# A change to a kernel

A Trainium2 kernel in raw Bass. Each change is traced through the code before it is run; then its result is given, and at the end why.

## The inputs

From the reference program:

~~~python
D_MODEL = 1024
BATCH = 1
SEQ = 2048
DEPTH = 2
DEC_BATCH = 8
DEC_SEQ = 1
PAST_LEN = 4096
PAGE_SIZE = 128
N_EVEN = (DEPTH + 1) // 2
N_ODD = DEPTH // 2
D_MIX = D_MODEL
D_A = D_MIX // 2
HD_A = 64
H_A = D_A // HD_A
R_W = 64
R_A = 64
D_B = D_MIX - D_A
S5_GROUP = 16
G_B = D_B // S5_GROUP
P_B = 64
D_C = D_MIX // 2
HD_C = 64
H_C = D_C // HD_C
Q_BLOCK = 128
SB_BIAS_HI = 4.0
SB_BIAS_LO = 8.0
D_D = D_MIX - D_C
H_D = 4
DV_D = D_D // H_D
DK_D = DV_D // 2
R_G = 16
GLA_TAU = 16.0
GLA_CHUNK = 64
N_SHIFT = 3 * D_A + R_W + R_A
N_PROJ_E = N_SHIFT + D_A + 2 * D_B
N_PROJ_O = 4 * D_C + 2 * H_D * DK_D + D_D + R_G + D_D
DEEPNORM_ALPHA = (2.0 * DEPTH) ** 0.25
DEEPNORM_BETA = (8.0 * DEPTH) ** -0.25
LN_EPS = 1e-5
GN_EPS = 64e-5
RMS_EPS = 1e-5
kernel_name = 'hybrid_rwkv7_s5_stickbreak_gla_decode_step'
~~~

The reference program's inputs, by name, type and shape:

~~~text
x_prompt: float32 [1, 2048, 1024]
x_sample: float32 [8, 1, 1024]
state_rwkv: float32 [1, 8, 8, 64, 64]
state_shift: float32 [1, 8, 1664]
state_s5_re: float32 [1, 8, 32, 64]
state_s5_im: float32 [1, 8, 32, 64]
cache_k: float32 [1, 320, 128, 8, 64]
cache_v: float32 [1, 320, 128, 8, 64]
state_gla: float32 [1, 8, 4, 64, 128]
page_table: int32 [8, 32]
ln_g: float32 [2, 1024]
ln_b: float32 [2, 1024]
w_in_e: float32 [1, 1024, 3200]
mu_shift: float32 [1, 1664]
rwkv_w0: float32 [1, 512]
rwkv_w2: float32 [1, 64, 512]
rwkv_a0: float32 [1, 512]
rwkv_a2: float32 [1, 64, 512]
rwkv_k_k: float32 [1, 512]
rwkv_k_a: float32 [1, 512]
rwkv_r_k: float32 [1, 8, 64]
rwkv_gn_g: float32 [1, 512]
rwkv_gn_b: float32 [1, 512]
s5_lambda_re: float32 [1, 32, 64]
s5_lambda_im: float32 [1, 32, 64]
s5_log_dt: float32 [1, 32]
s5_b_re: float32 [1, 32, 64, 16]
s5_b_im: float32 [1, 32, 64, 16]
s5_c_re: float32 [1, 32, 16, 64]
s5_c_im: float32 [1, 32, 16, 64]
s5_d: float32 [1, 512]
s5_glu_w: float32 [1, 512, 512]
s5_glu_b: float32 [1, 512]
w_out_e: float32 [1, 1024, 1024]
w_in_o: float32 [1, 1024, 3600]
sb_bias: float32 [1, 8]
gla_alpha_w: float32 [1, 16, 256]
gla_alpha_b: float32 [1, 256]
gla_gn_g: float32 [1, 512]
w_out_o: float32 [1, 1024, 1024]
~~~

## The kernel

This version passes the check below. Parts that the changes do not touch are left out, as marked.

~~~python
from contextlib import ExitStack
import numpy as np
import concourse.bass as bass
from concourse import mybir
F32 = mybir.dt.float32
I32 = mybir.dt.int32
F32R = mybir.dt.float32r
ALU = mybir.AluOpType
ACT = mybir.ActivationFunctionType
AX = mybir.AxisListType
P = 128
D = 1024
KT = D // P
SEQ = 2048
NS = 8
COLS = SEQ + NS
TT = SEQ // P
CH = 64
NCH = SEQ // CH
PAGES = 32
BLK = 412
NBLK = -(-COLS // BLK)
# ... lines 23 to 47 left out
    def sb(self, name, shape, dt=F32):
        return self.ctx.enter_context(self.nc.sbuf_tensor(f"{self.name}_{name}", shape, dt))
# ... lines 50 to 58 left out
def low_part(eng, low, x, hi):
    return eng.tensor_tensor(low.bitcast(F32R), x, hi, ALU.subtract)
# ... lines 61 to 65 left out
def project_u(nc, x, w, out, out_s):
    W, NB = 512, 4
    with Stage(nc, "pu") as s:
        wr, wh, wl = (s.sb(n, [P, KT, W]) for n in ("w", "w_high", "w_low"))
# ... lines 70 to 73 left out
        w_in, x0_in = ([s.sem(f"{n}{k}") for k in range(KT)] for n in ("w_in", "x0_in"))
        x_in = [s.sem("x_in0"), s.sem("x_in1")]
        s_in, w_high, w_low, x0_high, x0_low, x_high, x_low, s_high, s_low, acc_done, acc_ev, o_st = (s.sem(n) for n in (
# ... lines 77 to 83 left out
        def _(sp):
            for k in range(KT):
                sp.dma_start(wr[:, k, :], w[:, k, :]).then_inc(w_in[k], 16)
# ... lines 87 to 96 left out
        def _(pool):
            for k in range(KT):
                pool.wait_ge(w_high, k + 1)
                low_part(pool, wl[:, k], wr[:, k], wh[:, k]).then_inc(w_low, 1)
            for b in (1, 2, 3):
                pool.wait_ge(x_high, b)
                low_part(pool, flat(xl, b % 2), flat(xr, b % 2), flat(xh, b % 2)).then_inc(x_low, 1)
        @block.vector
        def _(dve):
            for k in range(KT):
# ... lines 107 to 109 left out
                low_part(dve, xl[:, 0, k], xr[:, 0, k], xh[:, 0, k]).then_inc(x0_low, 1)
            for b in (1, 2, 3):
# ... lines 112 to 115 left out
                if b == 1:
# ... lines 117 to 119 left out
                    low_part(dve, sl[:, :, :], sr[:, :, :], sh[:, :, :]).then_inc(s_low, 1)
        @block.tensor
        def _(pe):
            part = lambda t, k, n: t[:, k, n * P:(n + 1) * P]
            for k in range(KT):
                pe.wait_ge(w_low, k + 1)
# ... lines 126 to 142 left out
            for k in range(KT):
                mm = product(pe, acc[0][0:NS, :], (sh[:, k, :], sl[:, k, :]), (wh[:, k], wl[:, k]), k == 0, k == KT - 1)
            mm.then_inc(acc_done, 1)
        @block.scalar
        def _(act):
            for k in range(KT):
                act.wait_ge(w_in[k], 16)
                act.copy(wh[:, k].bitcast(F32R), wr[:, k]).then_inc(w_high, 1)
            for i in range(4 * NB + 1):
                b, n = divmod(i, 4)
                rows = P if b < NB else NS
# ... lines 154 to 156 left out
                act.copy(ot[0:rows, n, :], acc[b % 2 * 4 + n][0:rows, :]).then_inc(acc_ev, 1)
                act.wait_ge(acc_ev, i + 1)
                dst = out[n, :, cols(b)] if b < NB else out_s
                act.dma_start(dst, ot[0:rows, n, :]).then_inc(slot[n], 16)
            for n in range(4):
                act.wait_ge(slot[n], 16 * (NB + (n == 0)))
class Tail:
    W2, NB = 256, SEQ // 256
    def __init__(self, nc, name, even, src, w, x_res, gain, shift, const, y_tok, xT_out):
        self.even, self.src, self.w, self.x_res, self.gain, self.shift = even, src, w, x_res, gain, shift
# ... lines 167 to 173 stand in the diff
            self.g, self.b = sb("gain", [P, D]), sb("shift", [P, D])
            self.st, self.mv, self.sd = two("stats", [P, 2, 6]), two("mean_var", [P, 2]), two("std", [P, 2])
            self.gate, self.rs = two("gate", [P, 4, self.W2]), sb("rstd", [P, 4, self.W2])
            self.ones, self.eps, self.leps = sb("ones", [P, P]), sb("eps", [P, 1]), sb("ln_eps", [P, 1])
            if even:
                self.gate_b, self.bonus, self.yb = (two(n, [P, 4, self.W2]) for n in ("gate_b", "bonus", "yb"))
                self.sig, self.gw, self.gb = sb("sig", [P, 4, self.W2]), sb("glu_w", [P, 4, 512]), sb("glu_b", [P, 4])
                self.pr, self.idt, self.yT = sb("prm", [P, 4, 10]), sb("ident", [P, P]), two("yT", [P, KT, P])
# ... lines 182 to 185 left out
            self.pb = [s.ps(f"part{n}", [P, 512]) for n in range(3)]
            self.w_in = [s.sem(f"w_in{k}") for k in range(KT)]
            self.w_low = [s.sem("w_low_even"), s.sem("w_low_odd")]
            self.CST_B = 48 if even else 16
            self.cst_b = s.sem("cst_b")
            (self.w_high, self.cst, self.lnc, self.eset, self.p_pe, self.p_ev, self.silu, self.sq, self.sig_ok, self.half,
             self.rstd, self.own, self.cat_ok, self.c_high, self.c_low, self.acc_pe, self.acc_ev, self.var, self.std0,
             self.std, self.y_ok, self.tr_pe, self.yT_ok) = (s.sem(n) for n in (
                 "w_high", "cst", "lnc", "eset", "p_pe", "p_ev", "silu", "sq", "sig", "half", "rstd", "own", "cat_ok",
# ... lines 195 to 197 left out
            self.UNITS = 6 if even else 2
# ... lines 199 to 208 left out
    def rows(self, t):
        return P if t < TT else NS
    def loaded(self, b):
        return 16 * sum((8 if n < self.NB else 5) if self.even else 3 for n in range(b % 2, b + 1, 2))
    def flat(self, t, w):
        return t[:, :, 0:w]
    def sync(self, sp):
        def load(b):
            q, c, w = b % 2, self.cols(b), self.width(b)
            def get(dst, src):
                sp.dma_start(dst, src).then_inc(self.b_in[q], 16)
# ... lines 220 to 223 left out
            if self.even:
                y_a, bonus, gate_a, y_b, gate_b = self.src
                get(self.cb[q][:, 0:4, 0:w], y_a[:, :, c])
                get(self.gate[q][:, :, 0:w], tiles(gate_a))
# ... lines 228 to 236 left out
            else:
                cat, o_d, gate = self.src
                get(self.cb[q][:, 4:8, 0:w], tiles(o_d))
# ... lines 240 to 248 stand in the diff
            sp.dma_start(self.xr[t % 2][0:self.rows(t), :], self.x_res[t * P:t * P + self.rows(t), :]
                         ).then_inc(self.r_in[t % 2], 16)
        sp.dma_start(self.ones[:, :], self.const["bones"] if self.even else self.const["all_ones"]).then_inc(self.cst, 16)
        load(0)
        if not self.even:
            maps = [(self.gn[:, :], self.const["gla_gn"])]
        else:
            maps = [(self.gw[:, :, :], self.const["glu_w"]), (self.gb[:, :], self.const["glu_b"]),
# ... lines 257 to 268 stand in the diff
        residual(0)
        residual(1)
        for b in range(self.NB):
# ... lines 272 to 276 left out
    def tensor(self, pe):
        def part(b, n, ready, step):
# ... lines 279 to 282 left out
        def sums(b, n, x, i):
# ... lines 284 to 287 left out
            part(b, n, None, step)
        def front(b):
            q, w = b % 2, self.width(b)
            if not self.even:
# ... lines 292 to 297 left out
            if b == 0:
                pe.wait_ge(self.cst_b, self.CST_B)
# ... lines 300 to 308 left out
        def back(b):
            if b == 0:
                pe.wait_ge(self.cst, 16)
            pe.wait_ge(self.sq, b + 1)
            for i in (0, 1):
                sums(b, self.UNITS - 2 + i, self.rs, i)
        def tile(t, halves=(0, 1)):
            h, r = t % 2, slice(0, self.rows(t))
            pe.wait_ge(self.c_low, t + 1)
            if t == 0 and 0 in halves:
                for k in range(KT):
                    pe.wait_ge(self.w_low[k % 2], k // 2 + 1)
# ... lines 321 to 325 left out
            for q in halves if t else ():
# ... lines 327 to 329 left out
                for k in range(KT):
                    mm = product(pe, self.acc[u % 3][r, :], (self.ch[h][:, k, r], self.cl[h][:, k, r]),
                                 (self.wh[:, k, c], self.wl[:, k, c]), k == 0, k == KT - 1)
                mm.then_inc(self.acc_pe, 1)
        def turned(t):
            if not self.even or t < 0:
                return
            h, n = t % 2, self.rows(t)
# ... lines 338 to 342 left out
            for k in range(KT):
                mm = pe.transpose(self.tr[:, k // 4, (k % 4) * P:(k % 4) * P + n], self.y[h][0:n, k * P:(k + 1) * P],
                                  self.idt[0:n, 0:n])
            mm.then_inc(self.tr_pe, 1)
        front(0)
        back(0)
        for b in range(self.NB):
            front(b + 1)
            tile(2 * b, (0,))
            back(b + 1)
# ... lines 353 to 356 left out
        tile(TT)
        turned(TT - 1)
        turned(TT)
# ... lines 360 to 374 stand in the diff
            low(t)
    def scalar(self, act):
        def weights(k):
# ... lines 378 to 388 stand in the diff
            if b:
                act.wait_ge(self.cat_ok, b)
            part = self.cb[q][:, 0:4, 0:w] if self.even else self.cb[q][:, 4:8, 0:w]
            act.activation(self.rs[:, :, 0:w], part, ACT.Square).then_inc(self.sq, 1)
            if self.even:
                for n in range(4):
                    u = 6 * b + 2 + n // 2
                    act.wait_ge(self.p_pe, u + 1)
                    o = act.activation(self.sig[:, n, 0:w], self.pb[u % 3][:, n % 2 * w:(n % 2 + 1) * w], ACT.Sigmoid,
                                       bias=self.gb[:, n:n + 1])
                    o.then_inc(self.p_ev if n % 2 else self.sig_ok, 1)
        def back(b):
            w = self.width(b)
            act.preload_act_table_set(LN_EXP)
            for i in (0, 1):
                u = (b + 1) * self.UNITS - 2 + i
                act.wait_ge(self.p_pe, u + 1)
                act.activation(self.rs[:, 2 * i:2 * i + 2, 0:w],
                               self.pb[u % 3][:, 0:2 * w].rearrange("p (k c) -> p k c", k=2), ACT.Ln,
# ... lines 408 to 413 stand in the diff
                act.preload_act_table_set(LN_EXP)
            act.wait_ge(self.var, t + 1)
            act.activation(self.sd[h][r, 0:1], self.mv[h][r, 1:2], ACT.Ln, bias=self.leps[r, 0:1]).then_inc(self.std0, 1)
            act.wait_ge(self.std0, t + 1)
            act.activation(self.sd[h][r, 1:2], self.sd[h][r, 0:1], ACT.Exp, scale=-0.5).then_inc(self.std, 1)
        def put(t):
            h, n = t % 2, self.rows(t)
            act.wait_ge(self.y_ok, t + 1)
            act.dma_start(self.y_tok[t * P:t * P + n, :], self.y[h][0:n, :]).then_inc(self.y_st[h], 16)
        def put_turned(t):
            h, n = t % 2, self.rows(t)
            if not self.even:
# ... lines 426 to 428 left out
                act.wait_ge(self.yT_st[h], 16 * (t // 2))
            act.copy(self.yT[h][:, :, 0:n], self.tr[:, :, :].rearrange("p q (k c) -> p (q k) c", c=P)[:, :, 0:n]
                     ).then_inc(self.yT_ok, 1)
# ... lines 432 to 442 stand in the diff
            if b:
                norm(2 * b - 1)
            front(b + 1)
            if b:
                put(2 * b - 1)
            back(b + 1)
# ... lines 449 to 459 left out
        for h in (0, 1):
            act.wait_ge(self.y_st[h], 16 * (TT // 2 + 1 - h))
            if self.even:
                act.wait_ge(self.yT_st[h], 16 * (TT // 2 + 1 - h))
    def vector(self, dve):
# ... lines 465 to 471 stand in the diff
            dve.wait_ge(self.p_pe, u + 1)
            if i == 0:
                dve.wait_ge(self.b_in[q], self.loaded(b))
# ... lines 475 to 477 left out
        def unit(b):
# ... lines 479 to 484 left out
            dve.wait_ge(self.silu, 2 * b + 2)
# ... lines 486 to 493 left out
        def scaled(b):
            q, w = b % 2, self.width(b)
            dve.wait_ge(self.rstd, b + 1)
            if self.even:
                t = self.cb[q][:, 0:4, 0:w]
                link(dve.tensor_tensor(t, t, self.rs[:, :, 0:w], ALU.mult))
                for j in range(4):
                    last = dve.tensor_scalar(self.cb[q][:, j, 0:w], self.cb[q][:, j, 0:w], self.pr[:, j, GN_G:GN_G + 1],
                                             self.pr[:, j, GN_B:GN_B + 1], ALU.mult, ALU.add)
                link(last)
                link(dve.tensor_tensor(t, t, self.bonus[q][:, :, 0:w], ALU.add))
            else:
                t = self.cb[q][:, 4:8, 0:w]
                for j in range(4):
                    last = dve.scalar_tensor_tensor(out=self.cb[q][:, 4 + j, 0:w], in0=self.cb[q][:, 4 + j, 0:w],
                                                    scalar=self.gn[:, j:j + 1], in1=self.rs[:, j, 0:w], op0=ALU.mult,
                                                    op1=ALU.mult)
                link(last)
                dve.wait_ge(self.silu, b + 1)
            dve.tensor_tensor(t, t, self.gate[q][:, :, 0:w], ALU.mult).then_inc(self.cat_ok, 1)
        def high(t):
            h, n = t % 2, self.rows(t)
            c = slice(h * P, h * P + n) if t < TT else slice(0, n)
            dve.wait_ge(self.cat_ok, t // 2 + 1)
            if t >= 2:
                dve.wait_ge(self.acc_pe, 2 * t - 2)
            high_part(dve, self.ch[h][:, :, 0:n], self.cb[t // 2 % 2][:, :, c]).then_inc(self.c_high, 1)
        def evict(t, q):
            h, r, u, c = t % 2, slice(0, self.rows(t)), 2 * t + q, slice(q * 512, q * 512 + 512)
            dve.wait_ge(self.acc_pe, u + 1)
            if q == 0:
                dve.wait_ge(self.r_in[h], 16 * (t // 2 + 1))
                if t >= 2:
                    dve.wait_ge(self.y_st[h], 16 * (t // 2))
                    if self.even:
# ... lines 529 to 533 left out
        def spread(t):
            h, r = t % 2, slice(0, self.rows(t))
            dve.bn_aggr(self.mv[h][r, :], self.st[h][r].rearrange("p a b -> p (a b)")).then_inc(self.var, 1)
        def norm(t):
            h, r = t % 2, slice(0, self.rows(t))
# ... lines 539 to 542 left out
            if t == 0:
                dve.wait_ge(self.lnc, 48 if self.even else 32)
            link(dve.tensor_tensor(y, y, self.g[r, :], ALU.mult))
            dve.tensor_tensor(y, y, self.b[r, :], ALU.add).then_inc(self.y_ok, 1)
        dve.memset(self.eps[:, :], GN_EPS if self.even else RMS_EPS).then_inc(self.eset, 1)
        dve.memset(self.leps[:, :], LN_EPS).then_inc(self.eset, 1)
        dve.wait_ge(self.cst_b, self.CST_B)
# ... lines 550 to 561 stand in the diff
            t = 2 * b
            if self.even:
                centre(b + 1, 0)
# ... lines 565 to 567 left out
            if self.even:
                centre(b + 1, 1)
            high(t + 1)
            if b:
                norm(t - 1)
            if self.even:
                unit(b + 1)
            evict(t, 0)
            scaled(b + 1)
            evict(t, 1)
            spread(t)
            high(t + 2)
# ... lines 580 to 588 left out
class Channels:
    PIECES = 4
    def __init__(self, s, xT, w, out, groups, stage, banks):
        self.xT, self.w, self.out, self.groups, self.stage = xT, w, out, groups, stage
        self.xh, self.xl = s.sb("x_high", [P, KT, COLS]), s.sb("x_low", [P, KT, COLS])
        self.wr = s.sb("w", [P, KT * P])
        self.wh, self.wl = s.sb("w_high", [P, 2, KT * P]), s.sb("w_low", [P, 2, KT * P])
# ... lines 596 to 601 left out
        self.w_in, self.w_high, self.w_low = s.sem("w_in"), s.sem("w_high"), s.sem("w_low")
# ... lines 603 to 606 left out
        self.begin = {}
        for t, (i, n, b) in enumerate(self.slot):
            self.begin.setdefault(i, t)
        self.opens = {t: i for i, t in self.begin.items()}
# ... lines 611 to 614 left out
    def load_w(self, eng, i):
        if i:
            eng.wait_ge(self.w_low, i)
        eng.dma_start(self.wr[:, :], self.w[self.groups[i][0]].rearrange("p k c -> p (k c)")).then_inc(self.w_in, 16)
# ... lines 619 to 630 left out
    def split_w(self, eng, i):
        eng.wait_ge(self.w_in, 16 * (i + 1))
        if i >= 2:
            eng.wait_ge(self.done, self.begin[i - 1])
        high_part(eng, self.wh[:, i % 2], self.wr[:, :]).then_inc(self.w_high, 1)
        eng.wait_ge(self.w_high, i + 1)
        low_part(eng, self.wl[:, i % 2], self.wr[:, :], self.wh[:, i % 2]).then_inc(self.w_low, 1)
    def split_x(self, dve, k):
        dve.wait_ge(self.x_in[k], 16)
        high_part(dve, self.xh[:, k, :], self.stage[k % 4]).then_inc(self.x_high[k], 1)
        if k % 3 != 1:
            dve.wait_ge(self.x_high[k], 1)
            low_part(dve, self.xl[:, k, :], self.stage[k % 4], self.xh[:, k, :]).then_inc(self.x_ready[k], 1)
    def low_x(self, pool):
        for k in range(1, KT, 3):
            pool.wait_ge(self.x_high[k], 1)
            low_part(pool, self.xl[:, k, :], self.stage[k % 4], self.xh[:, k, :]).then_inc(self.x_ready[k], 1)
    def part(self, pe, t, k):
# ... lines 649 to 651 left out
    def first(self, pe):
        pe.wait_ge(self.w_low, 1)
# ... lines 654 to 659 left out
    def multiply(self, pe, t):
        if t in self.opens:
            pe.wait_ge(self.w_low, self.opens[t] + 1)
# ... lines 663 to 666 left out
    def evict(self, copy, eng, t, more=()):
# ... lines 668 to 672 left out
        for dst in more:
            copy(dst, bank[:, hi - lo - NS:hi - lo])
        copy(self.ot[:, t % self.PIECES, 0:hi - lo], bank[:, 0:hi - lo]).then_inc(self.evicted, 1)
# ... lines 676 to 681 left out
def project_even(nc, xT, w, z, z_last, mu_low, prm, w2, a2, const, ops, wc, bonus, sample_vecs):
    UNITS = 4 * NRB
    WD = RW + NS
    with Stage(nc, "pe") as s:
        work = s.sb("work", [P, 36 * WD + 3])
        pj = Channels(s, xT, w, z, EVEN_GROUPS, [work[:, n * COLS:(n + 1) * COLS] for n in range(4)], 4)
# ... lines 688 to 698 left out
        low = s.sb("low", [P, COLS])
# ... lines 700 to 702 left out
        ones, idt = s.sb("ones", [P, P]), s.sb("id", [P, P])
# ... lines 704 to 718 left out
        START = {first(n): n for n in range(UNITS)}
        END = {first(n + 1) + 1: n for n in range(UNITS)}
# ... lines 721 to 724 left out
        def _(sp):
            pj.load_w(sp, 0)
            pj.load_x(sp)
            for dst, src in ((pr[:, :, :], prm), (mul[:, :], mu_low), (zl[:, :, :], z_last), (wa[0:64, :], w2[0:64, :]),
                             (wa[64:P, :], a2[64:P, :]), (ones[:, :], const["bones"]), (idt[:, :], const["ident"]),
                             (mask[:, :], const["reset"][:, 0:RW])):
                sp.dma_start(dst, src).then_inc(cst, 16)
# ... lines 732 to 839 left out
        def _(act):
# ... lines 841 to 843 left out
            def decays(n):
# ... lines 845 to 851 left out
                act.activation(al[n % 3][:, 0:w], lora[1][:, 0:w], ACT.Sigmoid,
                               bias=pr[:, j, A0:A0 + 1]).then_inc(lora_ev, 1)
                act.wait_ge(lora_ev, 2 * n + 2)
                act.wait_ge(kp_ok, n)
                act.activation(f[:, 0:w], al[n % 3][:, 0:w], ACT.Identity, scale=pr[:, j, KA_:KA_ + 1],
                               bias=om[:, j, 3:4]).then_inc(f_ok, 1)
# ... lines 858 to 1007 left out
HG = G // 2
TWO_PI = (6.28125, 1.93500518798828125e-3, 3.0199159819e-7)
ROUND = 1.5 * 2.0 ** 23
class StateSpace:
# ... lines 1012 to 1014 left out
        self.u, self.par, self.mats, self.skip, self.const = u, par, mats, skip, const
        self.y, self.fin, self.kept, self.trans, self.lags, self.bx, self.by = y, fin, kept, trans, lags, bx, by
        sb = lambda n, shape: s.sb("s5_" + n, shape)
# ... lines 1018 to 1024 left out
        self.sg, self.idt, self.jm = sb("sgn", [P, 1]), sb("id", [P, P]), sb("jm", [P, P])
# ... lines 1026 to 1177 left out
    def tables(self, dve):
# ... lines 1179 to 1199 left out
        for part in TWO_PI:
            src = c_(TH) if part == TWO_PI[0] else c_(R_)
# ... lines 1202 to 1264 left out
    def trig(self, dve, link, half):
# ... lines 1266 to 1268 left out
        for n in range(8):
            w = 1 << n
            rows = min(HG, 512 // w)
            for a in range(0, HG, rows):
                low, high, r = slice(0, w), slice(w, 2 * w), slice(a, a + rows)
# ... lines 1274 to 1343 left out
def rwkv_chunks(nc, ops, wc, const, y, s_out, space):
    with Stage(nc, "rc") as s_:
# ... lines 1346 to 1369 left out
         s_st) = (s_.sem(n) for n in ("cst", "zero", "m_pe", "m_sb", "x0", "x0_sb", "k_pe", "k_sb", "k_ok", "gh_pe",
                                      "gh_sb", "g5_pe", "rp", "mt", "s_pe", "s_sb", "y_pe", "y_sb", "s_st"))
# ... lines 1372 to 1622 left out
        def _(pool):
            pool.wait_ge(cst, 64)
            def part(c, n):
# ... lines 1626 to 1644 left out
def rwkv_samples(nc, vecs, state, ident, state_out, y):
    BH, VH = NS * 8, 32
    with Stage(nc, "rs") as s:
# ... lines 1648 to 1651 left out
        idt = s.sb("id", [P, P])
# ... lines 1653 to 1655 left out
        rows = [slice(0, 64), slice(64, 128)]
        vals = [slice(0, VH), slice(VH, 2 * VH)]
        @block.sync
        def _(sp):
            for h in (0, 1):
                sp.dma_start(S[rows[h], :, :], state[:, vals[h], :]).then_inc(ready, 16)
                sp.dma_start(vt[rows[h], :, :], vecs.rearrange("n b (h c) -> (b h) n c", c=64)).then_inc(ready, 16)
                sp.dma_start(vv[rows[h], :], vecs[S_V].rearrange("b (h c) -> (b h) c", c=64)[:, vals[h]]).then_inc(ready, 16)
            sp.dma_start(idt[:, :], ident).then_inc(ready, 16)
            sp.wait_ge(own, 7)
            for h in (0, 1):
                sp.dma_start(state_out[:, vals[h], :], S[rows[h], :, :]).then_inc(out, 16)
# ... lines 1668 to 1671 left out
        def _(dve):
# ... lines 1673 to 1686 left out
            for h in (0, 1):
                for e in (0, 1):
                    src = tr[0:VH, e * BH:(e + 1) * BH].rearrange("v (b j h) -> v h j b", j=4, h=2)[:, h]
                    at = 64 * h + VH * e
                    dve.tensor_copy(yc[at:at + VH, :, :], src).then_inc(yc_done, 1)
        @block.tensor
        def _(pe):
            pe.wait_ge(ready, 112)
            pe.wait_ge(y_done, 1)
            pe.transpose(tr[0:VH, 0:P], yt[:, :], idt[:, :]).then_inc(tr_done, 1)
def s5_samples(nc, u, par, h_in, kept_l, kept_m, kept_a, d_row, const, yT, h_out):
    with Stage(nc, "ss") as s:
# ... lines 1699 to 1706 left out
        sg, idt = s.sb("sgn", [P, 1]), s.sb("id", [P, P])
# ... lines 1708 to 1712 left out
        def _(sp):
# ... lines 1714 to 1718 left out
            for dst, src in loads:
                sp.dma_start(dst, src).then_inc(ready, 16)
# ... lines 1721 to 1760 left out
ODD_GROUPS = ([(0, range(NBLK)), (1, range(NBLK)), (2, [NBLK - 1]), (3, [NBLK - 1, *range(NBLK - 1)]),
               (2, range(NBLK - 1))] + [(n, range(NBLK)) for n in range(4, 21)])
HC, DC = 8, 64
CW = HC * DC
CLAMP = 2.0 ** 60
def project_odd(nc, xT, w, z, cache_k, cache_v, table, bias, const, q_rows, cat):
    PAIRS, GROUPS = PAGES // 2, PAGES // 4
    KR, VR = 3, 3
    HR = HC * PAGES
    with Stage(nc, "po") as s:
        work = s.sb("work", [P, KR * 2 * CW + VR * 4 * CW])
        pj = Channels(s, xT, w, z, ODD_GROUPS, [work[:, n * COLS:(n + 1) * COLS] for n in range(4)], 5)
# ... lines 1773 to 1778 left out
        bt, own, idt = s.sb("bias", [P, HC]), s.sb("own", [P, HC]), s.sb("id", [P, P])
# ... lines 1780 to 1784 left out
        (cst, tab, q_tr, q_ev, q_st, set_, prod, k_used, v_used, biased, exp_, cl, ln, spl, tri_pe, own_, arg, att_ok,
         o_ev, o_pe, gate, out, stored) = (s.sem(n) for n in (
# ... lines 1787 to 1792 left out
        START, PER = 16, 10
# ... lines 1794 to 1810 left out
        def _(sp):
# ... lines 1812 to 1814 left out
            for dst, src in ((idt[:, :], const["ident"]), (tri[:, :], const["tri"]), (own[:, :], const["own32"]),
                             (bt[:, :], bias.broadcast_to([P, HC]))):
                sp.dma_start(dst, src).then_inc(cst, 16)
# ... lines 1818 to 1822 left out
            def query(b):
                sp.dma_start(qb[:, b % 2, :], q_rows[b:b + 1, :].broadcast_to([P, CW])).then_inc(qb_in[b % 2], 16)
# ... lines 1825 to 1846 left out
        def _(pe):
# ... lines 1848 to 1869 left out
            for t in range(TAIL):
                if pj.banks <= t < pj.slots:
                    pj.multiply(pe, t)
                if t == Q_AT:
# ... lines 1874 to 1876 left out
                    for n in range(4):
                        mm = pe.transpose(stat[0:NS, n * P:(n + 1) * P], qc[:, n, :], idt[:, :])
# ... lines 1879 to 1882 left out
                    values(g)
                if t - PER - 4 in chain:
                    heads(chain[t - PER - 4])
# ... lines 1886 to 1891 stand in the diff
            for t in range(TAIL):
                if t < pj.slots:
                    i, n, b = pj.slot[t]
                    more = ()
                    if b == NBLK - 1 and n < 4:
                        more = (qc[:, n, :],)
                    if b == NBLK - 1 and 8 <= n < 12:
# ... lines 1899 to 1906 stand in the diff
                for g in at(groups, t - 1):
                    if g + VR < NS * GROUPS:
                        act.wait_ge(v_used, g + 1)
# ... lines 1910 to 1913 left out
                if t - 1 in chain:
                    act.wait_ge(cl, chain[t - 1] + 1)
                    act.wait_ge(tri_pe, chain[t - 1])
                    act.activation(flat(sp_), flat(e), ACT.Ln, bias=1.0).then_inc(ln, 1)
# ... lines 1918 to 1922 left out
            act.activation(gc[:, :, :], gc[:, :, :], ACT.Silu).then_inc(gate, 1)
# ... lines 1924 to 1926 left out
        def _(dve):
# ... lines 1928 to 1952 left out
            def bias_on(b):
                dve.wait_ge(k_used, PAIRS * (b + 1))
                dve.tensor_tensor(zs[b % 2][:, :, :], zs[b % 2][:, :, :], bt[:, :].rearrange("p (h o) -> p h o", o=1)
                                  .broadcast_to([P, HC, PAGES]), ALU.add).then_inc(biased, 1)
# ... lines 1957 to 1995 left out
            dve.wait_ge(gate, 1)
            dve.tensor_tensor(oc[:, :, :].rearrange("p n b -> p (n b)"), outp[:, 0:4 * NS],
                              gc[:, :, :].rearrange("p n b -> p (n b)"), ALU.mult).then_inc(out, 1)
PAIRS = HC // 2
STEPS = [(m, i, g) for m in range(PAIRS) for i in range(TT) for g in range(i // 4, -1, -1)]
FLIP = 3
def stick_prompt(nc, z, v, bias, const, cat):
    with Stage(nc, "sp") as s:
# ... lines 2004 to 2007 left out
        left = [two(f"left{h}", [P, SEQ + 1]) for h in (0, 1)]
        be, att, aT = two("beta", [P, 4, 512]), two("att", [P, 3, 512]), two("aT", [P, 2, 512])
        bt, nbt = s.sb("bias", [P, HC]), s.sb("bias_neg", [P, HC])
        idt, neg = s.sb("id", [P, P]), s.sb("neg", [P, P])
# ... lines 2012 to 2016 left out
        cst, rows, made = s.sem("cst"), s.sem("rows"), s.sem("made")
        kq_in, vg_in, high, split = s.sem("kq_in"), [s.sem("vg_in0"), s.sem("vg_in1")], s.sem("high"), s.sem("split")
        gate, gated, stored = s.sem("gate"), s.sem("gated"), [s.sem("stored0"), s.sem("stored1")]
# ... lines 2020 to 2022 left out
        N = len(STEPS)
        PER = N // PAIRS
        block = s.block()
        width = lambda n: (min(4 * STEPS[n][2] + 3, STEPS[n][1]) - 4 * STEPS[n][2] + 1) * P
        diagonal = lambda n: STEPS[n][2] == STEPS[n][1] // 4
        tile = lambda n: STEPS[n][0] * TT + STEPS[n][1]
# ... lines 2029 to 2043 stand in the diff
                             ).then_inc(vg_in[m % 2], 16)
                sp.dma_start(gt[m % 2][:, :], z[m + 8, :, 0:SEQ]).then_inc(vg_in[m % 2], 16)
            def store(m):
# ... lines 2047 to 2055 left out
                sp.wait_ge(stored[q], 16 * PAIRS // 2)
        @block.tensor
        def _(pe):
            pe.wait_ge(made, 2)
# ... lines 2060 to 2066 stand in the diff
                    pe.wait_ge(sc[1], n - 1)
                cq, ck = slice(i * P, (i + 1) * P), slice(4 * g * P, 4 * g * P + w)
                mm = [None, None]
                for t, (lhs, rhs) in enumerate(((ql, kh), (qh, kl), (qh, kh))):
# ... lines 2071 to 2080 left out
            def flip(n):
                for h in (0, 1):
# ... lines 2083 to 2085 left out
                    for b in range(width(n) // P):
                        mm = pe.transpose(tb[h][:, b * P:(b + 1) * P], att[h][:, n % 3, b * P:(b + 1) * P], idt[:, :])
                    mm.then_inc(t_pe[h], 1)
            def values(n):
# ... lines 2090 to 2092 left out
                if n % PER == 0:
# ... lines 2094 to 2113 left out
        def _(act):
            act.wait_ge(cst, 48)
            act.wait_ge(made, 3)
            def gates(m, half):
                c = slice(half * SEQ // 2, (half + 1) * SEQ // 2)
                act.wait_ge(vg_in[m % 2], 32 * (m // 2 + 1))
                act.wait_ge(split, 8 * (m + 1))
                act.activation(qr[:, c], gt[m % 2][:, c], ACT.Sigmoid).then_inc(gate, 1)
            def beta(n):
                w = width(n)
                for h in (0, 1):
# ... lines 2125 to 2128 left out
                    act.activation(be[h][:, n % 4, 0:w], zb[h][n % 2][:, 0:w], ACT.Sigmoid, scale=DC ** -0.5,
                                   bias=bt[:, head:head + 1]).then_inc(sig[h], 1)
            def keeps(n):
                w = width(n)
                for h in (0, 1):
                    act.wait_ge(sig[h], n + 1)
                    head = 2 * STEPS[n][0] + h
                    act.activation(zb[h][n % 2][:, 0:w], zb[h][n % 2][:, 0:w], ACT.Sigmoid,
                                   scale=-DC ** -0.5, bias=nbt[:, head:head + 1]).then_inc(kept[h], 1)
            def turned(n):
                w = width(n)
                act.wait_ge(t_pe[0], n + 1)
                act.copy(aT[0][:, n % 2, 0:w], tb[0][:, 0:w]).then_inc(t_ev[0], 1)
            for n in range(N + FLIP):
# ... lines 2143 to 2147 left out
                for half in (0, 1):
                    if n == 2 + half:
                        gates(0, half)
                    if n % PER == PER - 12 + half and n // PER + 1 < PAIRS:
# ... lines 2152 to 2166 stand in the diff
                hi, lo, x = ((qh[q], ql[q], qr), (kh[q], kl[q], kr))[which]
                if low:
                    dve.wait_ge(high, 4 * m + 2 * half + which + 1)
                    low_part(dve, lo[:, c], x[:, c], hi[:, c]).then_inc(split, 1)
                else:
                    if part == 0:
                        dve.wait_ge(kq_in, 32 * (m + 1))
                    high_part(dve, hi[:, c], x[:, c]).then_inc(high, 1)
                    dve.sem_inc(split, 1)
            def scan(n):
                w, at = width(n), 512 * STEPS[n][2]
                for h in (0, 1):
                    row = left[h][tile(n) % 2]
# ... lines 2180 to 2183 left out
                    else:
                        start = 1.0
                        if tile(n) >= 2:
                            dve.wait_ge(at_ok[h], END[tile(n) - 2] + 1)
                    dve.tensor_tensor_scan(row[:, at:at + w][:, ::-1], zb[h][n % 2][:, 0:w][:, ::-1],
                                           zero.broadcast_to([P, w]), start, ALU.mult, ALU.add).then_inc(sc[h], 1)
# ... lines 2190 to 2193 left out
            def collect(t):
                m, i = t // TT, t % TT
                c = slice(i * P, (i + 1) * P)
                dve.wait_ge(o_pe, t + 1)
# ... lines 2198 to 2211 stand in the diff
                while done < PAIRS * TT and n >= END[done] + FLIP + 2:
                    collect(done)
                    done += 1
            for t in range(done, PAIRS * TT):
                collect(t)
        @block.gpsimd
        def _(pool):
            def gates(m, half):
# ... lines 2220 to 2225 stand in the diff
                    pool.wait_ge(sc[h], n + 1)
                    if n >= 3:
                        pool.wait_ge(t_pe[h], n - 2)
                    pool.tensor_tensor(att[h][:, n % 3, 0:w], be[h][:, n % 4, 0:w],
                                       left[h][tile(n) % 2][:, at + 1:at + 1 + w], ALU.mult).then_inc(at_ok[h], 1)
                for half in (0, 1):
                    if n == 4 + half:
                        gates(0, half)
                    if n % PER == PER - 10 + half and n // PER + 1 < PAIRS:
                        gates(n // PER + 1, half)
# ... lines 2236 to 2238 left out
def project_values(nc, x, w, out, z, alpha_w, alpha_b, const, ops, wc, sample_vecs):
    GW, FIRST = 448, 3
    NU = 10
    with Stage(nc, "pv") as s:
        wr, wh, wl = (s.sb(n, [P, KT, D]) for n in ("w", "w_high", "w_low"))
        xr, xh, xl = (s.sb(n, [P, 2, KT, P]) for n in ("x", "x_high", "x_low"))
        ot = s.sb("o", [P, 2, D])
# ... lines 2246 to 2249 left out
        wt, bt, nb, idt = s.sb("aw", [P, 256]), s.sb("ab", [P, 2]), s.sb("nb", [P, 2]), s.sb("id", [P, P])
# ... lines 2251 to 2255 left out
        w_in, w_high = [s.sem(f"w_in{k}") for k in range(KT)], s.sem("w_high")
        w_low = [s.sem("w_low_even"), s.sem("w_low_odd")]
# ... lines 2258 to 2263 left out
        rows = lambda t: P if t < TT else NS
# ... lines 2265 to 2268 left out
        def _(sp):
            def tile(t):
                if t >= 2:
                    sp.wait_ge(x_low, t - 1)
                sp.dma_start(xr[:, t % 2, :, 0:rows(t)], x[:, :, t * P:t * P + rows(t)]).then_inc(x_in[t % 2], 16)
# ... lines 2274 to 2286 left out
            for k in range(KT):
                sp.dma_start(wr[:, k, :], w[:, k, :]).then_inc(w_in[k], 16)
            tile(1)
            for dst, src in ((wt[:, :], alpha_w), (bt[:, :], alpha_b), (mask[:, :], const["reset"][:, 0:GW]),
                             (end_mask[:, 0:width(NU - 1)], const["reset"][:, columns(NU // 2 - 1)]),
                             (idt[:, :], const["ident"])):
                sp.dma_start(dst, src).then_inc(cst, 16)
# ... lines 2294 to 2311 left out
        def _(pool):
            def tile(t):
# ... lines 2314 to 2317 left out
                low_part(pool, flat(xl, h), flat(xr, h), flat(xh, h)).then_inc(x_low, 1)
            tile(0)
            for k in range(0, KT, 2):
                pool.wait_ge(w_high, k + 1)
                low_part(pool, wl[:, k], wr[:, k], wh[:, k]).then_inc(w_low[0], 1)
# ... lines 2323 to 2325 left out
        def _(pe):
# ... lines 2327 to 2335 left out
            for k in range(KT):
                pe.wait_ge(w_low[k % 2], k // 2 + 1)
# ... lines 2338 to 2342 left out
            for t in range(1, TT + 1):
                h, r = t % 2, slice(0, rows(t))
                for j in (0, 1):
                    if t == FIRST + NU + 1 + j:
# ... lines 2347 to 2349 left out
                        pe.transpose(trp[:, j, :], vec[:, j].rearrange("p v b -> p (v b)"), idt[:, :]).then_inc(vtr, 1)
# ... lines 2351 to 2362 left out
        def _(act):
            for k in range(KT):
                act.wait_ge(w_in[k], 16)
                act.copy(wh[:, k].bitcast(F32R), wr[:, k]).then_inc(w_high, 1)
            act.preload_act_table_set(LN_EXP)
            def decays(n):
# ... lines 2369 to 2374 left out
                act.activation(l[q][:, 0:w], gb[q][:, 0:w], ACT.Exp, scale=-1.0, bias=nb[:, q:q + 1]).then_inc(e1, 1)
                act.wait_ge(cl, n + 1)
                act.activation(l[q][:, 0:w], l[q][:, 0:w], ACT.Ln, bias=1.0).then_inc(ln, 1)
# ... lines 2378 to 2389 left out
            def store(t):
                act.wait_ge(acc_ev, t + 1)
                act.dma_start(out[t, 0:rows(t), :], ot[0:rows(t), t % 2, :]).then_inc(o_st[t % 2], 16)
            for t in range(TT + 1):
# ... lines 2394 to 2398 left out
                for j in (0, 1):
                    if t == FIRST + NU + 1 + j:
                        act.wait_ge(vtr, j + 1)
                        act.copy(vecT[:, j, :], trp[0:3 * NS, j, :]).then_inc(vst, 1)
# ... lines 2403 to 2406 left out
        def _(dve):
            link = Chain(dve, own)
            def split(t):
# ... lines 2410 to 2455 left out
            for k in range(1, KT, 2):
                dve.wait_ge(w_high, k + 1)
                low_part(dve, wl[:, k], wr[:, k], wh[:, k]).then_inc(w_low[1], 1)
# ... lines 2459 to 2473 left out
def gla_chunks(nc, ops, v, wc, const, o, s_out, vecs, state_in, state_out):
    FL = 4
    BH, KQ = NS * HD, DK // 4
    with Stage(nc, "gc") as s:
# ... lines 2478 to 2482 left out
        mask, idt, wct = s.sb("mask", [P, P]), s.sb("id", [P, P]), s.sb("wc", [P, 2, NCH])
        b_sc, b_kh, b_s, b_o = ([s.ps(f"{n}{q}", [P, 512]) for q in (0, 1)] for n in ("b_sc", "b_kh", "b_s", "b_o"))
        cst, zero, zst, sc_pe, kh_pe, sc_ok, kh_ok, s_pe, s_sb, o_pe, o_ev, s_st = (s.sem(n) for n in (
            "cst", "zero", "zst", "sc_pe", "kh_pe", "sc_ok", "kh_ok", "s_pe", "s_sb", "o_pe", "o_ev", "s_st"))
# ... lines 2487 to 2492 left out
        rows = [slice(BH * n, BH * n + BH) for n in range(4)]
# ... lines 2494 to 2524 left out
        def _(pool):
            for c in range(NCH):
# ... lines 2527 to 2529 left out
                for h in (0, 1):
                    src = v[c // 2, 64 * (c % 2):64 * (c % 2) + 64, 512:1024]
# ... lines 2532 to 2703 left out
    before, upto = same & (t[:, None] < t[None, :]), same & (t[:, None] <= t[None, :])
# ... lines 2705 to 2792 left out
~~~

## The check

Each version is built for the chip and then run in the instruction-level simulator with its race detector on. The run must end, and the outputs must be finite and agree with the reference within bounds. A version can fail by a data race, a semaphore race, a deadlock, NaN or inf, wrong values, a read of memory that it has not written, or a refusal by the build. The simulator fills memory that was never written with NaN and refuses most reads of bytes that still belong to an earlier tile.

## Change 1, to the kernel above

~~~diff
--- before.py
+++ after.py
@@ -167,7 +167,8 @@
         self.const, self.y_tok, self.xT_out = const, y_tok, xT_out
         with Stage(nc, name) as s:
             sb, two = s.sb, lambda n, shape: [s.sb(f"{n}{q}", shape) for q in (0, 1)]
-            self.wr, self.wh, self.wl = sb("w", [P, 4, D]), sb("w_high", [P, KT, D]), sb("w_low", [P, KT, D])
+            self.WB = 4 if even else KT
+            self.wr, self.wh, self.wl = sb("w", [P, self.WB, D]), sb("w_high", [P, KT, D]), sb("w_low", [P, KT, D])
             self.cb = two("cat", [P, KT, self.W2])
             self.ch, self.cl = two("cat_high", [P, KT, P]), two("cat_low", [P, KT, P])
             self.xr, self.y = two("res", [P, D]), two("y", [P, D])
@@ -240,9 +241,9 @@
                 get(self.gate[q][:, :, 0:w], tiles(gate))
                 get(self.cb[q][:, 0:4, 0:w], tiles(cat))
         def weights(k):
-            if k >= 4:
+            if k >= self.WB:
                 sp.wait_ge(self.w_low[k % 2], (k - 4) // 2 + 1)
-            sp.dma_start(self.wr[:, k % 4, :], self.w[:, k, :]).then_inc(self.w_in[k], 16)
+            sp.dma_start(self.wr[:, k % self.WB, :], self.w[:, k, :]).then_inc(self.w_in[k], 16)
         def residual(t):
             if t >= 2:
                 sp.wait_ge(self.acc_ev, 2 * t - 2)
@@ -257,12 +258,12 @@
                     (self.pr[:, :, :], self.const["prm"])]
         for dst, src in maps:
             sp.dma_start(dst, src).then_inc(self.cst_b, 16)
-        for k in range(4):
+        for k in range(self.WB):
             weights(k)
         if self.even:
             sp.dma_start(self.idt[:, :], self.const["ident"]).then_inc(self.lnc, 16)
         load(1)
-        for k in range(4, KT):
+        for k in range(self.WB, KT):
             weights(k)
         for dst, src in ((self.g, self.gain), (self.b, self.shift)):
             sp.dma_start(dst[:, :], src.broadcast_to([P, D])).then_inc(self.lnc, 16)
@@ -360,15 +361,19 @@
     def gpsimd(self, pool):
         def weights(k):
             pool.wait_ge(self.w_high, k + 1)
-            low_part(pool, self.wl[:, k], self.wr[:, k % 4], self.wh[:, k]).then_inc(self.w_low[0], 1)
+            low_part(pool, self.wl[:, k], self.wr[:, k % self.WB], self.wh[:, k]).then_inc(self.w_low[0], 1)
         def low(t):
             h, n = t % 2, self.rows(t)
             c = slice(h * P, h * P + n) if t < TT else slice(0, n)
             pool.wait_ge(self.c_high, t + 1)
             low_part(pool, self.cl[h][:, :, 0:n], self.cb[t // 2 % 2][:, :, c], self.ch[h][:, :, 0:n]).then_inc(self.c_low, 1)
         weights(0)
-        weights(2)
-        low(0)
+        if self.even:
+            weights(2)
+            low(0)
+        else:
+            low(0)
+            weights(2)
         weights(4)
         weights(6)
         for t in range(1, TT + 1):
@@ -378,11 +383,12 @@
             act.wait_ge(self.w_in[k], 16)
             if k >= 4:
                 act.wait_ge(self.w_low[k % 2], (k - 4) // 2 + 1)
-            act.copy(self.wh[:, k].bitcast(F32R), self.wr[:, k % 4]).then_inc(self.w_high, 1)
+            act.copy(self.wh[:, k].bitcast(F32R), self.wr[:, k % self.WB]).then_inc(self.w_high, 1)
         def front(b):
             q, w = b % 2, self.width(b)
             act.wait_ge(self.b_in[q], self.loaded(b))
-            act.activation(self.gate[q][:, :, 0:w], self.gate[q][:, :, 0:w], ACT.Silu).then_inc(self.silu, 1)
+            if b or self.even:
+                act.activation(self.gate[q][:, :, 0:w], self.gate[q][:, :, 0:w], ACT.Silu).then_inc(self.silu, 1)
             if self.even:
                 act.activation(self.gate_b[q][:, :, 0:w], self.gate_b[q][:, :, 0:w], ACT.Silu).then_inc(self.silu, 1)
                 act.wait_ge(self.p_ev, 6 * b + 2)
@@ -408,6 +414,8 @@
                                scale=1.0 / (64 if self.even else DV), bias=self.eps[:, 0:1]).then_inc(self.p_ev, 1)
             act.wait_ge(self.p_ev, (b + 1) * self.UNITS)
             act.activation(self.rs[:, :, 0:w], self.rs[:, :, 0:w], ACT.Exp, scale=-0.5).then_inc(self.rstd, 1)
+            if b == 0 and not self.even:
+                act.activation(self.gate[0][:, :, :], self.gate[0][:, :, :], ACT.Silu).then_inc(self.silu, 1)
         def norm(t):
             h, r = t % 2, slice(0, self.rows(t))
             if t % 2:
@@ -432,11 +440,18 @@
             act.wait_ge(self.yT_ok, t + 1)
             act.dma_start(self.xT_out[:, :, t * P:t * P + n], self.yT[h][:, :, 0:n]).then_inc(self.yT_st[h], 16)
         act.wait_ge(self.eset, 2)
-        act.wait_ge(self.cst_b, self.CST_B)
+        if self.even:
+            act.wait_ge(self.cst_b, self.CST_B)
         front(0)
-        for k in range(4):
-            weights(k)
-        back(0)
+        if not self.even:
+            weights(0)
+            back(0)
+            for k in (1, 2, 3):
+                weights(k)
+        else:
+            for k in range(4):
+                weights(k)
+            back(0)
         for k in range(4, KT):
             weights(k)
         for b in range(self.NB):
@@ -465,7 +480,7 @@
         link = Chain(dve, self.own)
         def weights(k):
             dve.wait_ge(self.w_high, k + 1)
-            low_part(dve, self.wl[:, k], self.wr[:, k % 4], self.wh[:, k]).then_inc(self.w_low[1], 1)
+            low_part(dve, self.wl[:, k], self.wr[:, k % self.WB], self.wh[:, k]).then_inc(self.w_low[1], 1)
         def centre(b, i):
             q, w = b % 2, self.width(b)
             u = 6 * b + i
@@ -550,12 +565,16 @@
         if self.even:
             centre(0, 0)
             centre(0, 1)
-        weights(1)
-        weights(3)
-        if self.even:
+            weights(1)
+            weights(3)
             unit(0)
-        scaled(0)
-        high(0)
+            scaled(0)
+            high(0)
+        else:
+            scaled(0)
+            high(0)
+            weights(1)
+            weights(3)
         weights(5)
         weights(7)
         for b in range(self.NB):
@@ -1886,6 +1905,7 @@
         @block.scalar
         def _(act):
             act.preload_act_table_set(LN_EXP)
+            pj.load_w(act, 1)
             act.wait_ge(tab, 16)
             def values(g):
                 load_pages(act, vp[:, g % VR], cache_v, g // GROUPS, g % GROUPS * 4, v_in[g % VR])
@@ -1899,8 +1919,10 @@
                         more = (gc[:, n - 8, :],)
                     pj.evict(act.copy, act, t, more)
                     pj.store(act, t)
-                    if t in pj.opens and i + 1 < len(ODD_GROUPS):
+                    if t in pj.opens and 0 < i < len(ODD_GROUPS) - 1 and i != 2:
                         pj.load_w(act, i + 1)
+                    if t == pj.begin[1] + 3:
+                        pj.load_w(act, 3)
                 if t == PAGES_AT:
                     for g in range(VR):
                         values(g)
@@ -2029,15 +2051,15 @@
         END = {tile(n): n for n in range(N)}
         @block.sync
         def _(sp):
-            sp.dma_start(idt[:, :], const["ident"]).then_inc(cst, 16)
-            sp.dma_start(neg[:, :], const["neg"]).then_inc(cst, 16)
-            sp.dma_start(bt[:, :], bias.broadcast_to([P, HC])).then_inc(cst, 16)
             def load(m):
                 if m:
                     sp.wait_ge(split, 8 * m)
                     sp.wait_ge(gated, 2 * m)
                 sp.dma_start(kr[:, :], z[m + 4, :, 0:SEQ]).then_inc(kq_in, 16)
                 sp.dma_start(qr[:, :], z[m, :, 0:SEQ]).then_inc(kq_in, 16)
+                if m == 0:
+                    for dst, src in ((idt, const["ident"]), (neg, const["neg"]), (bt, bias.broadcast_to([P, HC]))):
+                        sp.dma_start(dst[:, :], src).then_inc(cst, 16)
                 if m > 1:
                     sp.wait_ge(stored[m % 2], 16 * (m // 2))
                 sp.dma_start(vt[m % 2][:, :, :], v[0:TT, :, m * P:(m + 1) * P].rearrange("t p c -> p t c")
@@ -2060,7 +2082,11 @@
             def scores(n):
                 m, i, g = STEPS[n]
                 q, w, b = m % 2, width(n), n % 2
-                if n % PER == 0:
+                if n == 0:
+                    pe.wait_ge(split, 4)
+                elif n == END[7] + 1:
+                    pe.wait_ge(split, 8)
+                elif n % PER == 0:
                     pe.wait_ge(split, 8 * (m + 1))
                 if n >= 2:
                     pe.wait_ge(sc[0], n - 1)
@@ -2152,15 +2178,11 @@
                         gates(n // PER + 1, half)
         @block.vector
         def _(dve):
-            for h in (0, 1):
-                for q in (0, 1):
-                    dve.memset(left[h][q][:, :], 1.0).then_inc(rows, 1)
             dve.memset(zero, 0.0).then_inc(rows, 1)
             dve.wait_ge(cst, 48)
             high_part(dve, idr[:, :], idt[:, :]).then_inc(made, 1)
             high_part(dve, negr[:, :], neg[:, :]).then_inc(made, 1)
             dve.tensor_scalar(nbt[:, :], bt[:, :], -1.0, None, ALU.mult).then_inc(made, 1)
-            dve.wait_ge(rows, 5)
             def splits(m, part):
                 half, low, which = part // 4, part % 4 // 2, part % 2
                 c, q = slice(half * SEQ // 2, (half + 1) * SEQ // 2), m % 2
@@ -2198,14 +2220,18 @@
                 if i == 0:
                     dve.wait_ge(gated, 2 * (m + 1))
                 dve.tensor_tensor(gt[m % 2][:, c], ob[t % 2][:, 0:P], gt[m % 2][:, c], ALU.mult).then_inc(o_ev, 1)
-            for part in range(8):
+            for part in range(4):
                 splits(0, part)
+            dve.wait_ge(rows, 5)
             done = 0
             for n in range(N + FLIP + 2):
                 if 0 <= n - FLIP < N:
                     turned(n - FLIP)
                 if n < N:
                     scan(n)
+                if n < 2:
+                    splits(0, 4 + 2 * n)
+                    splits(0, 5 + 2 * n)
                 at = n % PER - (PER - 22)
                 if 0 <= at < 8 and n // PER + 1 < PAIRS:
                     splits(n // PER + 1, at)
@@ -2220,6 +2246,9 @@
                 c = slice(half * SEQ // 2, (half + 1) * SEQ // 2)
                 pool.wait_ge(gate, 2 * m + half + 1)
                 pool.tensor_tensor(gt[m % 2][:, c], gt[m % 2][:, c], qr[:, c], ALU.mult).then_inc(gated, 1)
+            for q in (0, 1):
+                for h in (0, 1):
+                    pool.memset(left[h][q][:, :], 1.0).then_inc(rows, 1)
             for n in range(N):
                 w, at = width(n), 512 * STEPS[n][2]
                 for h in (0, 1):
~~~

### Trace

1. The hunks in order.
 - Tail `__init__`: `WB` is 4 (even) or 8 (odd); `wr` becomes `[P, WB, D]`.
 - Tail sync: slot `k % WB`, the wait on `w_low` only for `k >= WB`, and in odd all eight loads come before `load(1)`.
 - Tail gpsimd: slot index; odd runs `low(0)` before `weights(2)`.
 - Tail scalar: slot index; the odd Silu of `gate[0]` moves to the end of `back(0)`; odd drops the `cst_b` wait; odd order is `weights(0)`, `back(0)`, weights 1 to 3.
 - Tail vector: odd runs `scaled(0)`, `high(0)` before `weights(1)`, `weights(3)`.
 - project_odd scalar: `load_w(act, 1)` first; group 3 is loaded at `begin[1] + 3`.
 - stick_prompt sync: the `cst` loads follow `kr` and `qr` of m = 0.
 - stick_prompt PE: split waits of 4 and 8. Vector: parts 4 to 7 move into steps 0 and 1, and `rows` is waited for later. Pool: memsets of `left`.

2. Odd Tail space. `wr`, `wh`, `wl` take 32 KiB each, 96. `cat` 16, `ch` and `cl` 16, `res` and `y` 16, gain and shift 8, gate 8, `rs` 4 make 164 KiB, plus small tiles and the few left-out lines. The Trainium skill's SBUF page gives about 208 KiB usable. The margin is wide. In even, `WB = 4` reproduces the old shape and indices.

3. Odd weight slots. k = 0..7 go to slots 0..7, so no slot is reused and dropping sync's wait is right. Each copy waits `self.w_in[k], 16`; the pool and vector `low_part` wait `w_high >= k + 1` and read the same `k % self.WB`.

4. Can the odd prologue lock? The scalar waits for k >= 4 remain: k=4 needs `w_low[0] >= 1`, k=5 `w_low[1] >= 1`, k=6 `w_low[0] >= 2`, k=7 `w_low[1] >= 2`.
 - Scalar: `front(0)` waits b_in, then Square gives sq = 1. `weights(0)` gives w_high = 1. `back(0)` waits p_pe 1 and 2.
 - PE `back(0)` waits cst 16 and sq 1, both met. Ln raises p_ev to 2, Exp gives rstd = 1, Silu gives silu = 1. Copies 1 to 3 give w_high = 4.
 - Vector: `scaled(0)` waits rstd 1 and silu 1, both raised without needing `weights(1)`. It raises cat_ok, `high(0)` raises c_high, then `weights(1)` and `weights(3)` find w_high 2 and 4, giving w_low[1] = 1, 2.
 - Pool: `weights(0)` gives w_low[0] = 1, `low(0)` waits c_high 1, `weights(2)` gives 2. Scalar then passes k = 4..7.
 No edge leads back; the chain drains.

5. Is `gate[0]` read before Silu? `scaled(0)` has `dve.wait_ge(self.silu, b + 1)` ahead of the multiply. Silu of block 1 comes from `front(1)`, after `back(0)` in the strict FIFO, so silu = 1 can only be block 0's. `width(0)` is 256, the full tile. The b_in wait in `front(0)` precedes the moved Silu.

6. The dropped `cst_b` wait. Odd `cst_b` covers only `gn`, which the vector engine reads behind its own kept `dve.wait_ge(self.cst_b, self.CST_B)`, 16 for one load. Scalar's printed odd code reads `eps`, covered by `eset`. PE's `ones` has `cst`. The activation set after the Silu: `back(1)` preloads LN_EXP again, and no Ln or Exp stands between them.

7. `w_low` as a counter: each element still has one incrementing engine, in order 0,2,4,6 and 1,3,5,7, so `tile(0)`'s waits `k // 2 + 1` mean what they meant.

8. project_odd. NBLK = 5, so begin = 0, 5, 10, 11, 16, 20. The loads: 1 at the start, 2 at t = 5, 3 at t = 8, none at t = 10, 4 at t = 11, then one per group up to i = 20 loading 21 of 22. Each group is loaded once, in order. `load_w` waits `w_low >= i`, which follows the split of i-1; that split waited for its own `w_in`, so the single `wr` and `w_in` cannot be overtaken.

9. Can the scalar engine hang in the early waits? `load_w(1)` needs w_low 1. The first eviction already needed the PE product, which waits `w_low >= 1`, and only the `tab` wait stood before. At t = 8, w_low 3 needs `split_w(2)`: w_in 48 (load 2 was issued at t = 5) and done >= begin[1] = 5, already passed. PE slot 9 with five banks needs only old evictions. The place where the splitting engine calls `split_w(2)` is left out; printed attention starts at 16, so nothing shown makes it wait for scalar past t = 8.

10. stick_prompt constants. All three DMAs are issued in `load(0)` with no wait ahead of them; cst reaches 48. Vector and scalar wait 48; PE waits `made`, raised after it. `dst[:, :]` is formed for each of `idt`, `neg`, `bt`.

11. Is split >= 4 enough for PE? Parts 0, 1 are high q, k of columns 0..1023, and 2, 3 the low ones. `dve.sem_inc(split, 1)` is separate from the high write, so it is not a completion signal; but part 2 waits high 1 and part 3 waits high 2 before their own attached increments. All four increments are needed for 4, unless part 4's early increment could substitute for part 3's. Part 4 stands behind `scan(0)`, which consumes `zb` from scalar, in turn from `scores(0)`, which waited for 4. Its wait line is left out, but that chain is needed for its input. The substitution is excluded.

12. Which columns do steps 0..11 touch? i = 0..3 take one step each and 4..7 two: 12 steps, so `END[7] = 11`. At i = 7, g = 1, ck ends at 512 + 512 = 1024 and cq at 1024. Parts 4 to 7 write 1024..2047, disjoint. Step 12 (i = 8) waits 8. PER = 40, so that branch does not shadow step 40, which waits 16.

13. Split 8: parts 4, 5 after scan(0); 6, 7 after scan(1), waiting high 3 and 4. The next increment is `splits(1, 0)` at n = 18, after scan(18), hence after PE's wait at 12; its kq_in wait also follows sync's wait for 8.

14. Scalar `gates(0, 0)` at n = 2 waits split 8. That needs scan(1), so keeps(1). The per-step calls at 2143 to 2147 are left out but precede the gates; keeps(1), even one step late, is issued there. No cycle shows. Its write of `qr` follows part 6's read, and `kr` is reloaded only after split 8 and gated 2.

15. Pool memsets: four increments plus `zero`'s make rows = 5, and the vector waits `rows, 5` before scan(0); all five are needed, so no increment substitutes. Column SEQ keeps its 1.0. Pool reads `left` only behind `sc[h] >= n + 1`, which follows the rows wait. The target is SBUF, legal for GpSimd, and the memsets wait for nothing.

16. Weighing. No printed line gives a fault. The riskiest new access is PE reading half-split q and k at step 0, closed by `pe.wait_ge(split, 4)` together with the high waits inside parts 2 and 3 and by `END[7] + 1` for the second half. The leftover doubt is the unseen placement of `split_w(2)` and of the scalar calls. The forecast is that the version passes.

Verdict before the run: it passes the check (chance of passing: 88 in 100).

### Result

The version passed the check.

## Why change 1 passed

A near version deadlocked:

~~~text
DeadlockException: Deadlock detected!
simulate(): machine quiescent with 15 timeline(s) still parked — deadlock:
  Core 0: DVE waits for ACT, ACT waits for DVE.
  Core 0: DVE is stuck at I-43006 (EventSemaphore, just before kernel.py:2210): sp_kept0 (Sem116) is 3 and must be >= 4. ACT I-41062 (Activation, kernel.py:2162) would add 1, but comes 3 instructions after I-41056, where ACT is stuck; 156 more instructions would add to it.
  Core 0: ACT is stuck at I-41056 (Activation, kernel.py:2147): sp_split (Sem107) is 7 and must be 
~~~

From that version to this one:

~~~diff
--- before.py
+++ after.py
@@ -2230,6 +2230,7 @@
                 if n < N:
                     scan(n)
-                if n < 4:
-                    splits(0, 4 + n)
+                if n < 2:
+                    splits(0, 4 + 2 * n)
+                    splits(0, 5 + 2 * n)
                 at = n % PER - (PER - 22)
                 if 0 <= at < 8 and n // PER + 1 < PAIRS:
~~~

The easiest place to break is the loop between the vector and scalar engines in `stick_prompt`. At trip 2 the scalar engine runs `gates(0, half)`, which holds `act.wait_ge(split, 8 * (m + 1))`, so it needs split 8. The vector engine now makes parts 4 to 7 between scans, and each `scan(n)` needs the scalar engine's `keeps(n)`.

Here `if n < 2` with `splits(0, 4 + 2 * n)` and `splits(0, 5 + 2 * n)` takes split to 6 after `scan(0)` and 8 after `scan(1)`. That needs `keeps(1)` at most, and `keeps(1)` is issued before the gates.

The near version made one part a trip for `n < 4`, so the eighth increment stood behind `scan(3)`. Its run stopped with `sp_split` at 7, which is the count after `scan(2)`, and with DVE waiting for `sp_kept0` >= 4, which `keeps(3)` would raise. ACT was stuck 3 instructions before that activation. Since split never reached 8, the stuck one is `gates(0, 0)`; the printed message cuts off the required value, but the code gives 8.

The deciding rule comes from the code and the message: an in-order engine's wait must be met by work that needs nothing issued later on that engine.

The trace in hindsight. The forecast was right. Step 14 decided it: split 8 needs only `scan(1)`, hence `keeps(1)`. Step 14 rested on left-out calls: "even one step late, is issued there" was assumed. The near run supports it, since `sp_kept0` was already 3 when ACT stopped at `gates(0, 0)`, so `keeps(0)` to `keeps(2)` had been issued. Step 9 rested on the unseen place of `split_w(2)`, and step 11 on an unseen wait line; the pass shows no deadlock or reported race there in the simulator. Step 16 named PE's first read of half-split data as the riskiest access, while the near failure lay in the wait that step 14 checked. What a chip does is not run.

To carry over. When preparatory work is moved between the trips of a pipelined loop, find the first trip at which another engine waits for its full count, and check that the last increment needs nothing that engine issues after that wait.
